# A change to a kernel

A Trainium2 kernel in raw Bass. Each change is traced through the code before it is run; then its result is given, and at the end why.

## The inputs

From the reference program:

~~~python
D_MODEL = 1024
BATCH = 1
SEQ = 512
DEPTH = 1
D_MIX = D_MODEL
N_HEADS_A = 8
HEAD_DIM_A = 64
D_A = N_HEADS_A * HEAD_DIM_A
N_IDX_HEADS = 8
IDX_DIM = 32
TOPK_MAX = 256
Q_BLOCK = 128
N_HEADS_M = 4
HEAD_DIM_M = 128
D_M = N_HEADS_M * HEAD_DIM_M
CONV_K = 4
CHUNK = 64
N_GROUPS = 4
EXPERTS_PER_GROUP = 8
N_EXPERTS = N_GROUPS * EXPERTS_PER_GROUP
TOP_K_EXPERTS = 2
D_EXPERT = 256
D_PLE = 256
LN_EPS = 1e-5
NEG_BIG = -1e30
DEEPNORM_ALPHA = (2.0 * DEPTH) ** 0.25
DEEPNORM_BETA = (8.0 * DEPTH) ** -0.25
IN_SPLITS = (D_A, D_A, D_A, N_IDX_HEADS * IDX_DIM, IDX_DIM, N_IDX_HEADS, D_M, D_M, D_M, D_M, N_HEADS_M, N_HEADS_M)
D_IN_PROJ = 3 * D_A + N_IDX_HEADS * IDX_DIM + IDX_DIM + N_IDX_HEADS + 4 * D_M + 2 * N_HEADS_M
kernel_name = 'hymba_dsa_mlstm_hiermoe_deepnorm'
~~~

The reference program's inputs, by name, type and shape:

~~~text
x: float32 [1, 512, 1024]
p: float32 [1, 1, 512, 256]
w_in: float32 [1, 1024, 3888]
b_igate: float32 [1, 4]
b_fgate: float32 [1, 4]
conv_w: float32 [1, 4, 1024]
conv_b: float32 [1, 1024]
gn_w: float32 [1, 512]
w_out: float32 [1, 1024, 1024]
ln1_g: float32 [1, 1024]
ln1_b: float32 [1, 1024]
router_group_w: float32 [1, 1024, 4]
router_group_b: float32 [1, 4]
router_expert_w: float32 [1, 1024, 32]
router_expert_b: float32 [1, 32]
expert_w_gate: float32 [1, 32, 1024, 256]
expert_w_up: float32 [1, 32, 1024, 256]
expert_w_down: float32 [1, 32, 256, 1024]
ln2_g: float32 [1, 1024]
ln2_b: float32 [1, 1024]
ple_gate_w: float32 [1, 1024, 1024]
ple_proj_w: float32 [1, 256, 1024]
~~~

## The kernel

This version passes the check below. Parts that the changes do not touch are left out, as marked.

~~~python
import concourse.bass as bass
from concourse import mybir
from contextlib import ExitStack
F32 = mybir.dt.float32
F32R = mybir.dt.float32r
BF16 = mybir.dt.bfloat16
I32 = mybir.dt.int32
ALU = mybir.AluOpType
ACT = mybir.ActivationFunctionType
AXX = mybir.AxisListType.X
P = 128
SEQ, DM = 512, 1024
NT, NK = SEQ // P, DM // P
# ... lines 14 to 26 left out
PW = NK * P
WIDE = 3 * P
NE, EG, GROUPS = 32, 8, 4
DE = 256
BLOCKS = SEQ // P
GW = 2048
EW = 3 * GW
SLOTS = 4
SEATS = 64
WIDES = 8
ORDER = [0, 1, 2, 3, 4, 8, 9, 5, 10, 11, 6, 12, 13, 7] + list(range(14, NE))
ITEM = [(n, 2 * r + q if r < WIDES else r + WIDES) for n, r in enumerate(ORDER) for q in range(2 if r < WIDES else 1)]
ITEMS = len(ITEM)
# ... lines 40 to 45 stand in the diff
TAKEN = -3.0e38
def hybrid_layer(nc, d, out, x1_dram, pair_dram):
    ctx = ExitStack()
    with ctx:
        def sb(name, shape, dt=F32):
            return ctx.enter_context(nc.sbuf_tensor(name, shape, dt))
        def sem(name):
            return ctx.enter_context(nc.semaphore(name))
        raw = sb("raw", [P, 12 * PW])
        res = sb("res", [P, NT * DM])
        y = sb("y", [P, NT, DM])
        pa = sb("pa", [P, 9536])
# ... lines 58 to 71 left out
        row_got, row_put = sb("row_got", [P, ITEMS], I32), sb("row_put", [P, ITEMS], I32)
        order = sb("order", [P, NE], I32)
        most = sb("most", [P, 1], I32)
        with ExitStack() as shared:
            w_hi = shared.enter_context(nc.sbuf_tensor("w_hi", [P, 6 * PW], F32R))
            w_lo = shared.enter_context(nc.sbuf_tensor("w_lo", [P, 6 * PW], F32R))
            a_hi = shared.enter_context(nc.sbuf_tensor("a_hi", [P, NK, SEQ], F32R))
            a_lo = shared.enter_context(nc.sbuf_tensor("a_lo", [P, NK, SEQ], F32R))
        slots = sb("slots", [P, 12 * PW])
        rows_x = sb("rows_x", [P, 2 * NK * SEQ])
        bank = [ctx.enter_context(nc.psum_tensor(f"bank{i}", [P, 512], F32)) for i in range(8)]
        proj_bank = bank[0:2]
        score_bank = bank[2:4]
        turn_bank, attn_bank = bank[4], bank[5]
        lstm_bank = bank[6:8]
        turned_1 = [bank[4], bank[0], bank[5], bank[1], bank[6], bank[2], bank[7], bank[3]]
        turned_2 = bank[0:4]
        gu_bank = [bank[0], bank[6]]
        index_bank = [bank[2], bank[3], bank[5], bank[7]]
        x_raw = res[:, :].rearrange("p (k t) -> p k t", k=NK)
        RAWS = 2
        wide_raw = raw[:, RAWS * PW:RAWS * PW + NK * WIDE]
        scratch = raw[:, RAWS * PW + NK * WIDE:12 * PW]
        index_hi, index_lo = (m[:, 3 * PW:3 * PW + SMALL * SEQ].rearrange("p (a t) -> p a t", a=SMALL)
                              for m in (w_hi, w_lo))
        at16 = 3 * PW + SMALL * SEQ
        w16_hi, w16_lo = (m[:, at16:at16 + PW].rearrange("p (k c) -> p k c", k=NK) for m in (w_hi, w_lo))
# ... lines 99 to 101 left out
        SO = [None, 0, 256, 640]
# ... lines 103 to 118 left out
        def take(n):
            at[0] += n
            return pa[:, at[0] - n:at[0]]
# ... lines 122 to 136 left out
        row_inv = small[:, 16:24].rearrange("p (t h) -> p t h", h=2)
        best = small[:, 24:48].rearrange("p (b n) -> p b n", b=3)
        den = small[:, 48:52]
        den_inv = small[:, 52:56]
        stats = small[:, 56:80].rearrange("p (s c) -> p s c", s=NT)
# ... lines 142 to 148 stand in the diff
        r_bias = take(36)
        one_g, eq_g, dif_g = [take(NT * GROUPS).rearrange("p (t g) -> p t g", t=NT) for _ in range(3)]
        one_e = [take(NT * EG).rearrange("p (t e) -> p t e", t=NT) for _ in range(2)]
        e_log, eq_e = [take(NT * EG).rearrange("p (t e) -> p t e", t=NT) for _ in range(2)]
        picked = take(NT * NE).rearrange("p (t e g) -> p t e g", t=NT, e=EG)
# ... lines 154 to 163 left out
        token, tile_256, col_key, sort_base, half_row = take(1), take(2 * NT), take(ITEMS), take(NE), take(1)
# ... lines 165 to 173 left out
        y_flat = y[:, :, :].rearrange("p t c -> p (t c)")
        HD = DM // 2
        x_got = [y_flat[:, i * HD:(i + 1) * HD] for i in range(4)]
        xt = [rows_x[:, i * HD:(i + 1) * HD] for i in range(2)]
        y_out = [rows_x[:, (2 + i) * HD:(3 + i) * HD] for i in range(4)]
        ht = rows_x[:, 6 * HD:6 * HD + P]
        spare = 6 * HD + P
# ... lines 181 to 186 stand in the diff
            return raw[:, 2 * GW + t * 2 * DM:2 * GW + (t + 1) * 2 * DM].rearrange("p (k c) -> p k c", k=2)
        wr_raw = y_flat[:, GW + 1024:GW + 1024 + NK * 36].rearrange("p (k c) -> p k c", k=NK)
        stat8 = small[:, 0:48].rearrange("p (t c) -> p t c", t=NT)
        mv8 = small[:, 48:56].rearrange("p (t c) -> p t c", t=NT)
# ... lines 191 to 196 stand in the diff
        s_x = [sem(f"s_x{c}") for c in range(4)]
        s_const = sem("s_const")
        s_w16 = sem("s_w16")
        s_raw = [sem(f"s_raw{i}") for i in range(RAWS)]
        s_xhi, s_xlo = sem("s_xhi"), sem("s_xlo")
# ... lines 202 to 222 left out
        s_quarter = [sem(f"s_quarter{q}") for q in range(4)]
# ... lines 224 to 230 left out
        s_x1t, s_x1hi, s_x1lo = sem("s_x1t"), sem("s_x1hi"), sem("s_x1lo")
        s_rc = sem("s_rc")
        s_wr, s_wrs, s_rp, s_rt, s_ra = sem("s_wr"), sem("s_wrs"), sem("s_rp"), sem("s_rt"), sem("s_ra")
        s_rb = sem("s_rb")
# ... lines 235 to 241 stand in the diff
        s_put = [sem(f"s_put{a}") for a in range(4)]
        s_block = sem("s_block")
        s_xt, s_xv = sem("s_xt"), sem("s_xv")
        s_silu, s_h, s_th, s_ht = sem("s_silu"), sem("s_h"), sem("s_th"), sem("s_ht")
# ... lines 246 to 252 stand in the diff
        UNIT = [(3 - i % 3, i % 4 + 4 * (i // 12)) for i in range(3 * HI_)]
        def kind(n):
            return (None, n) if n < SMALL else ((n - SMALL) // STEPS, (n - SMALL) % STEPS)
        def step_no(g, j):
            return SMALL + g * STEPS + j
# ... lines 258 to 269 left out
        def group(m, q):
            return m[:, q * GW:(q + 1) * GW].rearrange("p (u c) -> p u c", u=4)
        OSLOT = [1, 2, 0, 1]
        ORAW = [0, GW, 8192, 8192 + GW]
# ... lines 274 to 276 left out
        def expert_blocks(eng, run):
            run(0, 0, 0)
            fullest = eng.value_load(most[0:1, 0:1], min_val=0, max_val=SEQ)
            with eng.If(fullest > P):
                with eng.Fori(1, SEQ // SEATS) as b:
                    run(b, b * NE + ITEMS - NE, b * NE - NE)
        def wait_count(eng, sem_, value):
            if isinstance(value, int) and value <= 0:
                return
            eng.wait_ge(sem_, value)
            if not isinstance(value, int) and eng in (nc.sync, nc.gpsimd):
                eng.sem_inc(s_idle, 1)
# ... lines 289 to 295 stand in the diff
            for e in range(SLOTS):
                step(e, e, e)
            with eng.Fori(1, NE // SLOTS - 1) as i:
                for s in range(SLOTS):
                    step(SLOTS * i + s, s, None)
            for e in range(NE - SLOTS, NE):
                step(e, e % SLOTS, e)
        block = ctx.enter_context(nc.Block())
        @block.sync
        def _(sp):
            for c in range(4):
                sp.dma_start(x_raw[:, 2 * c:2 * c + 2, :], d["xT"][:, 2 * c:2 * c + 2, :]).then_inc(s_x[c], 16)
                if c == 0:
                    sp.dma_start(raw[:, 0:PW], d["w_in"][0, :, :]).then_inc(s_raw[0], 16)
# ... lines 310 to 313 left out
            for i in range(1, NPIECE):
# ... lines 315 to 317 left out
                sp.dma_start(raw[:, r * PW:(r + 1) * PW], d["w_in"][i, :, :]).then_inc(s_raw[r], 16)
# ... lines 319 to 327 left out
            for q in range(4):
                sp.dma_start(raw[:, ORAW[q]:ORAW[q] + GW], d["w_out"][OUT_Q[q], :, :]).then_inc(s_quarter[q], 16)
# ... lines 330 to 338 left out
            def load(e, s, q):
                src = d["w_exp"][bass.ds(e, 1), :, q * GW:(q + 1) * GW].rearrange("a p c -> p (a c)")
                sp.dma_start(pieces[s][q], src).then_inc(s_ew[s][q], 16)
            def first_items():
                sp.wait_ge(s_olo, 2)
                for q in range(3):
                    load(0, 0, q)
                for q in range(3):
                    if q:
                        sp.wait_ge(s_olo, 2 + q)
                    load(1, 1, q)
# ... lines 350 to 353 left out
                for s in (2, 3):
                    for q in range(2):
                        load(s, s, q)
                sp.wait_ge(s_rp, 2)
                for s in (2, 3):
                    load(s, s, 2)
                sp.dma_start(ln_g, d["ln2_g"].partition_broadcast(P)).then_inc(s_lnw2, 16)
                sp.dma_start(ln_b, d["ln2_b"].partition_broadcast(P)).then_inc(s_lnw2, 16)
                sp.dma_start(p_raw, d["pT"]).then_inc(s_pr, 16)
                sp.dma_start(proj_raw, d["ple_proj"]).then_inc(s_pw, 16)
                sp.wait_ge(s_rows, 3)
                before = None
                for n in range(SLOTS, NE):
                    e = sp.value_load(order[0:1, ORDER[n]:ORDER[n] + 1], min_val=0, max_val=NE - 1)
                    for q in range(2):
                        if n >= RINGS:
                            sp.wait_ge(s_gu, 2 * LAST[n - RINGS] + q + 1)
                        load(e, n % RINGS, q)
                    if n > RINGS:
                        sp.wait_ge(s_dn, LAST[n - RINGS - 1] + 1)
                    if n > SLOTS:
                        load(before, (n - 1) % RINGS, 2)
# ... lines 376 to 420 stand in the diff
            g = nc.gpsimd
            g.memset(w_hi[:, at16:at16 + PW].bitcast(F32), 0.0).then_inc(s_pad, 1)
            g.memset(w_lo[:, at16:at16 + PW].bitcast(F32), 0.0).then_inc(s_pad, 1)
            g.memset(ident[:, :], 0.0).then_inc(s_setup, 1)
# ... lines 425 to 443 left out
            def split(i):
                pool.wait_ge(s_whi, i + 1)
                r = i % RAWS
                g.tensor_tensor(ring(w_lo, i), raw[:, r * PW:(r + 1) * PW], ring(w_hi, i).bitcast(F32),
                                ALU.subtract).then_inc(s_wlo, 1)
            def split_wide(grp):
                pool.wait_ge(s_widehi, grp + 1)
                g.tensor_tensor(wide(w_lo), wide_raw, wide(w_hi).bitcast(F32), ALU.subtract).then_inc(s_widelo, 1)
# ... lines 452 to 481 left out
            def split_out(q):
                pool.wait_ge(s_ohi, q + 1)
                g.tensor_tensor(group(w_lo, OSLOT[q]), raw[:, ORAW[q]:ORAW[q] + GW].rearrange("p (u c) -> p u c", u=4),
                                group(w_hi, OSLOT[q]).bitcast(F32), ALU.subtract).then_inc(s_olo, 1)
# ... lines 486 to 497 left out
            g.iota(col_key[:, 0:FIXED].rearrange("p (e q) -> p e q", q=2), pattern=[[EG, SLOTS], [1, 2]], base=0,
                   channel_multiplier=0, **flags).then_inc(s_rc, 1)
            for e in range(SLOTS):
                g.memset(sort_base[:, e:e + 1], float(NE - 1 - e + (SLOTS - e) * 2 ** 15)).then_inc(s_rc, 1)
            g.iota(sort_base[:, SLOTS:NE], pattern=[[-1, NE - SLOTS]], base=NE - 1 - SLOTS, channel_multiplier=0,
# ... lines 503 to 521 left out
            def scatter(T, s, c):
                wait_count(pool, s_outa, T + 1)
                g.indirect_dma_start(out=pair_halves,
                                     out_offset=bass.IndirectOffsetOnAxis(ap=row_put[:, c:c + 1], axis=0),
                                     in_=y_out[s], in_offset=None,
                                     bounds_check=4 * SEQ - 1, oob_is_err=False).then_inc(s_put[s], 16)
            def run(b, base, first):
# ... lines 529 to 544 left out
                        scatter(base + i - 1, (i - 1) % 4, column[i - 1])
                scatter(base + items - 1, (items - 1) % 4, column[items - 1])
                for s in range(4):
                    wait_count(pool, s_got[s], 4 * (base + items))
                for s in range(4):
# ... lines 550 to 566 stand in the diff
            def round_piece(i):
                if i >= RING:
                    act.wait_ge(s_proj, step_of(i - RING) + 1)
                r = i % RAWS
                act.wait_ge(s_raw[r], 16 * (i // RAWS + 1))
                a.activation(ring(w_hi, i), raw[:, r * PW:(r + 1) * PW], ACT.Copy).then_inc(s_whi, 1)
            def round_wide(grp):
# ... lines 574 to 576 left out
                a.activation(wide(w_hi), wide_raw, ACT.Copy).then_inc(s_widehi, 1)
            def evacuate(n):
                act.wait_ge(s_proj, n + 1)
                grp, j = kind(n)
                src = proj_bank[n % 2]
                if grp is None:
                    a.activation(index_hi[:, j, :], src[:, :], ACT.Copy).then_inc(s_evac, 1)
                    return
                par = grp % 2
                if j == 0:
# ... lines 587 to 590 left out
                    a.activation(q_t[:, par, :], src[:, :], ACT.Identity, scale=q_scale[:, grp:grp + 1])\
                        .then_inc(s_evac, 1)
                elif j == 1:
                    a.activation(k_t[:, par, :], src[:, :], ACT.Copy).then_inc(s_evac, 1)
                elif j < TALL:
                    if grp >= 1:
                        act.wait_ge(s_cacc, 8 * grp)
                    a.activation(pre[:, j - 2, 3:515], src[:, :], ACT.Copy).then_inc(s_evac, 1)
                else:
# ... lines 600 to 604 left out
                    a.activation(v_a[:, par, t, :], src[:, 0:P], ACT.Copy)
                    a.activation(v_m[:, par, t, 0:P], src[:, P:2 * P], ACT.Copy)
                    a.activation(o_m[:, par, t, :], src[:, 2 * P:WIDE], ACT.Tanh, scale=0.5).then_inc(s_evac, 1)
# ... lines 608 to 635 left out
            def lstm_hidden(h):
# ... lines 637 to 639 left out
                for half in range(2):
                    a.activation(hidden[:, 2 * half:2 * half + 2, :],
                                 lstm_bank[half][:, 0:258].rearrange("p (s c) -> p s c", s=2), ACT.Copy)\
# ... lines 643 to 664 left out
            def round_x(c):
                act.wait_ge(s_x[c], 16)
                a.activation(a_hi[:, 2 * c:2 * c + 2, :], x_raw[:, 2 * c:2 * c + 2, :], ACT.Copy).then_inc(s_xhi, 1)
# ... lines 668 to 674 left out
            a.activation(w16_hi.rearrange("p k (g c) -> p k g c", g=4)[:, :, :, 0:4],
                         w16.rearrange("p k (g c) -> p k g c", g=4), ACT.Copy).then_inc(s_w16s, 1)
# ... lines 677 to 693 left out
            def round_out(q):
                act.wait_ge(s_quarter[q], 16)
# ... lines 696 to 699 left out
                a.activation(group(w_hi, OSLOT[q]), raw[:, ORAW[q]:ORAW[q] + GW].rearrange("p (u c) -> p u c", u=4),
                             ACT.Copy).then_inc(s_ohi, 1)
            for j in range(NG):
                work(NG, j)
                for i in (2 * j, 2 * j + 1):
# ... lines 705 to 707 left out
                    a.activation(a_hi[:, TURNS[i], :], proj_bank[i % 2][:, :], ACT.Copy).then_inc(s_yhi, 1)
# ... lines 709 to 712 left out
            a.activation(w_hi[:, WR_AT:3 * GW], wr_raw.rearrange("p k c -> p (k c)"), ACT.Copy).then_inc(s_wrs, 1)
            def copy_logits(half):
                act.wait_ge(s_rp, half + 1)
                c = slice(half * 2 * P, (half + 1) * 2 * P)
                a.activation(logit_rows[:, c], bank[4][0:36, c], ACT.Copy).then_inc(s_ra, 1)
            for u in range(2 * NT):
                t, half = u // 2, u % 2
                act.wait_ge(s_x1t, u + 1)
                a.activation(a_hi[:, 4 * half:4 * half + 4, t * P:(t + 1) * P],
                             turned_1[u][:, :].rearrange("p (k c) -> p k c", k=4), ACT.Copy).then_inc(s_x1hi, 1)
                if u == 5:
                    copy_logits(0)
            copy_logits(1)
            act.wait_ge(s_rt, RT_GROUP)
            a.activation(dif_g, dif_g, ACT.Exp).then_inc(s_ra, 1)
            act.wait_ge(s_rt, RT_SECOND)
# ... lines 729 to 735 stand in the diff
                wait_count(act, s_h, T)
                a.activation(silu_g, gu_bank[par][:, 0:P], ACT.Silu).then_inc(s_silu, 1)
            def put_out(T, s):
# ... lines 739 to 744 stand in the diff
                        silu(T, T % 2)
# ... lines 746 to 751 stand in the diff
                    if known != 0:
                        put_out(base + e - 1, (s - 1) % 4)
# ... lines 754 to 776 stand in the diff
                    round_gate(2)
                act.wait_ge(s_x2t, u + 1)
                a.activation(a_hi[:, 4 * half:4 * half + 4, t * P:(t + 1) * P],
                             turned_2[u % 4][:, :].rearrange("p (k c) -> p k c", k=4), ACT.Copy).then_inc(s_x2hi, 1)
            round_gate(3)
# ... lines 782 to 789 stand in the diff
            for c in range(4):
                dve.wait_ge(s_xhi, c + 1)
                v.tensor_tensor(a_lo[:, 2 * c:2 * c + 2, :], x_raw[:, 2 * c:2 * c + 2, :],
                                a_hi[:, 2 * c:2 * c + 2, :].bitcast(F32), ALU.subtract).then_inc(s_xlo, 1)
            dve.wait_ge(s_w16s, 1)
            w16_parts = [m.rearrange("p k (g c) -> p k g c", g=4)[:, :, :, 0:4] for m in (w16_lo, w16_hi)]
            v.tensor_tensor(w16_parts[0], w16.rearrange("p k (g c) -> p k g c", g=4), w16_parts[1].bitcast(F32),
                            ALU.subtract).then_inc(s_w16s, 1)
            def index_low(n):
                dve.wait_ge(s_evac, n + 1)
                v.tensor_tensor(index_lo[:, n, :], proj_bank[n % 2][:, :], index_hi[:, n, :].bitcast(F32),
                                ALU.subtract).then_inc(s_ilo, 1)
# ... lines 802 to 821 left out
            def gate_rows():
                dve.wait_ge(s_row_a, 2)
                v.scalar_tensor_tensor(out=f_row, in0=f_row, scalar=0.0, in1=c_row, op0=ALU.min,
                                       op1=ALU.subtract).then_inc(s_row_v, 1)
# ... lines 826 to 828 left out
                v.tensor_tensor(i_row, i_row, c_row, ALU.subtract).then_inc(s_row_v, 1)
# ... lines 830 to 852 left out
            def top_keys():
                dve.wait_ge(s_fut, 3)
                n = 0
                for r in range(TOPK // 8):
                    for b in range(1, NT):
                        src = (score if r == 0 else left)[:, SO[b]:SO[b] + (b + 1) * P]
                        if r:
                            dve.wait_ge(s_top, 6 * (r - 1) + 3 + b)
                        v.max(best[:, b - 1, :], src).then_inc(s_top, 1)
                    for b in range(1, NT):
                        src = (score if r == 0 else left)[:, SO[b]:SO[b] + (b + 1) * P]
                        dve.wait_ge(s_top, 6 * r + b)
                        v.match_replace(left[:, SO[b]:SO[b] + (b + 1) * P], best[:, b - 1, :], src, TAKEN)\
# ... lines 866 to 884 left out
            def mask_scores(g, u):
# ... lines 886 to 890 left out
                v.tensor_tensor_reduce(out=masked[:, U % 2, 0:n], in0=score_bank[U % 2][:, 0:n],
                                       in1=mdist[:, MO[b]:MO[b] + n], scale=1.0, scalar=-3.0e38,
                                       op0=ALU.subtract, op1=ALU.max,
# ... lines 894 to 949 left out
            def lstm_out(h):
# ... lines 951 to 978 left out
                for t in range(NT):
                    step(v.tensor_scalar(hid[:, t, :], hid[:, t, :], mean_var[:, t, 0:1], rstd[:, t:t + 1],
                                         ALU.subtract, ALU.mult))
# ... lines 982 to 1018 left out
            for j in range(NG):
                work(NG, j)
                for i in (2 * j, 2 * j + 1):
# ... lines 1022 to 1025 left out
                    v.tensor_tensor(a_lo[:, k, :], proj_bank[i % 2][:, :], a_hi[:, k, :].bitcast(F32),
                                    ALU.subtract).then_inc(s_ylo, 1)
            def residual(t, half):
                r = mine[:, t, half * 512:(half + 1) * 512]
                v.scalar_tensor_tensor(out=r, in0=r, scalar=ALPHA, in1=bank[4 * (1 - half) + t][:, :],
# ... lines 1031 to 1039 left out
            def norm_apply(t, done):
                m = mine[:, t, :]
                v.scalar_tensor_tensor(out=m, in0=m, scalar=mv8[:, t, 0:1], in1=ln_g, op0=ALU.subtract,
# ... lines 1043 to 1046 left out
            def turned_low(u, banks, hi, lo):
                t, half = u // 2, u % 2
                dve.wait_ge(hi, u + 1)
                v.tensor_tensor(a_lo[:, 4 * half:4 * half + 4, t * P:(t + 1) * P],
                                banks[u % len(banks)][:, :].rearrange("p (k c) -> p k c", k=4),
                                a_hi[:, 4 * half:4 * half + 4, t * P:(t + 1) * P].bitcast(F32), ALU.subtract)\
                    .then_inc(lo, 1)
            def norm_tiles(prepare, ready, done, weights, banks, hi, lo):
                for t in range(NT + 1):
                    if t < NT:
                        prepare(t)
                    if t:
                        if t == 1:
                            dve.wait_ge(weights, 32)
# ... lines 1061 to 1068 left out
            v.tensor_tensor(w_lo[:, WR_AT:3 * GW], wr_raw.rearrange("p k c -> p (k c)"),
                            w_hi[:, WR_AT:3 * GW].bitcast(F32), ALU.subtract).then_inc(s_wrs, 1)
# ... lines 1071 to 1102 left out
            step(v.tensor_tensor(logit, bank[0][:, 0:NT * 36].rearrange("p (t c) -> p t c", t=NT),
# ... lines 1104 to 1107 left out
            step(v.tensor_tensor(dif_g, g_logit, spread(col[0], GROUPS), ALU.subtract))
# ... lines 1109 to 1123 left out
            step(v.tensor_tensor(col[5], col[0], col[2], ALU.subtract))
# ... lines 1125 to 1143 left out
            places_of = bank[6][:, 0:NT * NE].rearrange("p (t e) -> p t e", t=NT)
# ... lines 1145 to 1174 left out
            def rows(c0, c1):
                count = c1 - c0
                low, high = bank[7][:, 0:count], bank[7][:, count:2 * count]
# ... lines 1178 to 1193 left out
            counts = bank[6][:, NT * NE:(NT + 1) * NE]
# ... lines 1195 to 1197 left out
            for r in range(NE // 8):
                settle()
                src = sort_left if r else sort_key
                step(v.max(sorted_key[:, 8 * r:8 * r + 8], src))
                if r < NE // 8 - 1:
                    settle()
                    step(v.match_replace(sort_left, sorted_key[:, 8 * r:8 * r + 8], src, -1.0))
# ... lines 1205 to 1214 left out
            step(v.tensor_tensor(col_key[:, FIXED:2 * WIDES].rearrange("p (e q) -> p e q", q=2),
                                 order_8[:, SLOTS:WIDES].unsqueeze(2).broadcast_to([P, WIDES - SLOTS, 2]),
                                 col_key[:, 0:2].unsqueeze(1).broadcast_to([P, WIDES - SLOTS, 2]), ALU.add))
            step(v.tensor_copy(col_key[:, 2 * WIDES:ITEMS], order_8[:, WIDES:NE]))
            settle()
            columns(FIXED, ITEMS)
            values(found, NE)
            dve.wait_ge(s_tabp, 2)
            rows(FIXED, ITEMS)
# ... lines 1224 to 1236 left out
            def tokens(T, par):
                dve.wait_ge(s_xt, T + 1)
                wait_count(dve, s_gu, 2 * T - 2)
                v.tensor_copy(xt[par], bank[2 + par][:, :]).then_inc(s_xv, 1)
            def copy_hidden(T):
                dve.wait_ge(s_th, T + 1)
                v.tensor_copy(ht, bank[1][:, 0:P]).then_inc(s_ht, 1)
# ... lines 1244 to 1247 left out
            def run(b, base, first):
                if isinstance(b, int):
                    tokens(0, 0)
                    for T in range(ITEMS):
                        if T:
                            copy_hidden(T - 1)
                        if T + 1 < ITEMS:
# ... lines 1255 to 1260 stand in the diff
                def step(e, s, known):
                    if known != 0:
                        copy_hidden(base + e - 1)
                    if known != NE - 1:
                        tokens(base + e + 1, 1 - s % 2)
                    product(base + e, s % 2)
# ... lines 1267 to 1276 stand in the diff
                dve.wait_ge(s_pair[t], 16)
                for k in range(2):
                    dve.wait_ge(s_r2, NT + 2 * t + k)
                    v.scalar_tensor_tensor(out=mine[:, t, :], in0=pair_of(t)[:, k, :], scalar=gate_w[k][:, t:t + 1],
# ... lines 1281 to 1285 left out
            norm_tiles(expert_sum, s_rs2, s_ln2, s_lnw2, turned_2, s_x2hi, s_x2lo)
            dve.wait_ge(s_ghi, 4)
            v.tensor_tensor(group(w_lo, OSLOT[3]), y_flat[:, GW:2 * GW].rearrange("p (u c) -> p u c", u=4),
                            group(w_hi, OSLOT[3]).bitcast(F32), ALU.subtract).then_inc(s_glo3, 1)
# ... lines 1290 to 1296 stand in the diff
        @block.tensor
        def _(pe):
            t_ = nc.tensor
            def three(o, lh, ll, rh, rl, first, last):
                t_.matmul(o, lh, rh, start=first, stop=False)
                t_.matmul(o, lh, rl, start=False, stop=False)
                return t_.matmul(o, ll, rh, start=False, stop=last)
            def project(n):
# ... lines 1305 to 1311 left out
                if i is not None:
                    pe.wait_ge(s_wlo, i + 1)
                    wh, wl = (ring(m, i).rearrange("p (k c) -> p k c", k=NK) for m in (w_hi, w_lo))
                    for k in range(NK):
                        if n == 0 and k % 2 == 0:
                            pe.wait_ge(s_xlo, k // 2 + 1)
                        mm = three(o[:, :], wh[:, k, :], wl[:, k, :], a_hi[:, k, :], a_lo[:, k, :],
                                   k == 0, k == NK - 1)
                else:
                    pe.wait_ge(s_widelo, grp + 1)
                    wh, wl = (wide(m).rearrange("p (k c) -> p k c", k=NK) for m in (w_hi, w_lo))
                    t = j - TALL
                    for k in range(NK):
                        mm = three(o[:, 0:WIDE], a_hi[:, k, t * P:(t + 1) * P], a_lo[:, k, t * P:(t + 1) * P],
                                   wh[:, k, :], wl[:, k, :], k == 0, k == NK - 1)
                mm.then_inc(s_proj, 1)
            def gates_a():
                pe.wait_ge(s_w16s, 2)
                for k in range(NK):
                    mm = three(lstm_bank[0][:, :], w16_hi[:, k, :], w16_lo[:, k, :], a_hi[:, k, :], a_lo[:, k, :],
                               k == 0, k == NK - 1)
                mm.then_inc(s_gate_p, 1)
            def gates_turn():
                pe.wait_ge(s_setup, 16)
                pe.wait_ge(s_gate_e, 1)
                for t in range(NT):
                    mm = t_.transpose(turn_bank[:, t * WIDX:(t + 1) * WIDX], w_rows[:, t * P:(t + 1) * P],
                                      ident[0:WIDX, 0:WIDX])
                mm.then_inc(s_row_p, 1)
            def gates_b():
                pe.wait_ge(s_row_v, 10)
                for t in range(NT):
                    mm = t_.transpose(lstm_bank[0][:, t * HM:(t + 1) * HM], i_row[:, t * P:(t + 1) * P],
# ... lines 1345 to 1347 left out
                for t in range(NT):
                    mm = t_.transpose(lstm_bank[0][:, 16 + t * HM:16 + (t + 1) * HM], g_row[:, t * P:(t + 1) * P],
                                      ident[0:HM, 0:HM])
                mm.then_inc(s_col_p, 1)
            def index_scores():
                pe.wait_ge(s_ilo, SMALL)
                for first in range(0, 3 * HI_, 4):
                    for part in range(3):
                        for n in range(first, first + 4):
# ... lines 1357 to 1362 left out
                            mm = t_.matmul(index_bank[n % 4][:, 0:(b + 1) * P], q, k, start=part == 0, stop=part == 2)
                            if part == 2:
                                mm.then_inc(s_idx, 1)
            def qk(g, u):
# ... lines 1367 to 1374 left out
                t_.matmul(score_bank[U % 2][:, 0:(b + 1) * P], q_t[rows, g % 2, b * P:(b + 1) * P],
                          k_t[rows, g % 2, 0:(b + 1) * P], start=True, stop=True).then_inc(s_qk, 1)
            def turn(g, u):
# ... lines 1378 to 1381 left out
                for s in range(b + 1):
                    mm = t_.transpose(turn_bank[:, s * P:(s + 1) * P], prob[:, U % 2, s * P:(s + 1) * P], ident[:, :])
                mm.then_inc(s_turn, 1)
            def pv(g, u):
# ... lines 1386 to 1392 left out
                for s in range(b + 1):
                    mm = t_.matmul(o, prob_t[:, U % 2, s * P:(s + 1) * P], v_a[:, g % 2, s, hh * DA:(hh + 1) * DA],
                                   start=s == 0, stop=s == b)
                mm.then_inc(s_pv, 1)
            def lstm_broadcast(h):
# ... lines 1398 to 1401 left out
                t_.matmul(lstm_bank[1][:, :], sel_head[:, h, :], nega_row, start=True, stop=True).then_inc(s_gbc, 1)
            def lstm_qk(h, b):
# ... lines 1404 to 1411 left out
                t_.matmul(lstm_bank[b % 2][:, 0:SEQ - b * P], qk_m[:, 1, b * P:(b + 1) * P], qk_m[:, 0, b * P:SEQ],
                          start=True, stop=True).then_inc(s_mqk, 1)
            def lstm_num(h):
                pe.wait_ge(s_mw, 4 * (h + 1))
                pe.wait_ge(s_evac, step_no(h, STEPS - 1) + 1)
                for t in range(NT):
                    o = lstm_bank[t // 2][:, (t % 2) * 129:(t % 2 + 1) * 129]
                    for s in range(t + 1):
                        mm = t_.matmul(o, weight[:, LO_[s] + (t - s) * P:LO_[s] + (t - s + 1) * P],
# ... lines 1421 to 1456 left out
            def turn_y(i):
# ... lines 1458 to 1461 left out
                for t in range(NT):
                    mm = t_.transpose(proj_bank[i % 2][:, t * P:(t + 1) * P], y[:, t, k * P:(k + 1) * P], ident[:, :])
# ... lines 1464 to 1469 left out
            def token_major(q, t, place):
                o = bank[4 + t if q < 2 else t]
                wh, wl = group(w_hi, OSLOT[place]), group(w_lo, OSLOT[place])
                for kk in range(4):
                    k = 4 * (q % 2) + kk
                    mm = three(o[:, :], a_hi[:, k, t * P:(t + 1) * P], a_lo[:, k, t * P:(t + 1) * P],
# ... lines 1476 to 1496 left out
            def turn_tile(t, banks, done, low):
                for half in range(2):
# ... lines 1499 to 1501 left out
                    for k in range(4):
                        mm = t_.transpose(banks[u % len(banks)][:, k * P:(k + 1) * P],
                                          mine[:, t, (4 * half + k) * P:(4 * half + k + 1) * P], ident[:, :])
                    mm.then_inc(done, 1)
            wr_hi = w_hi[:, WR_AT:3 * GW].rearrange("p (k c) -> p k c", k=NK)
            wr_lo = w_lo[:, WR_AT:3 * GW].rearrange("p (k c) -> p k c", k=NK)
            def route(half):
                pe.wait_ge(s_x1lo, 4 * half + 4)
                c = slice(half * 2 * P, (half + 1) * 2 * P)
                for k in range(NK):
                    mm = three(bank[4][0:36, c], wr_hi[:, k, :], wr_lo[:, k, :], a_hi[:, k, c], a_lo[:, k, c],
                               k == 0, k == NK - 1)
                mm.then_inc(s_rp, 1)
            def turn_logits(half):
                pe.wait_ge(s_ra, half + 1)
                for t in (2 * half, 2 * half + 1):
                    mm = t_.transpose(bank[0][:, t * 36:(t + 1) * 36], logit_rows[:, t * P:(t + 1) * P],
# ... lines 1519 to 1530 left out
            def places():
                pe.wait_ge(s_cho, 1)
                pe.wait_ge(s_rc, 15)
                for t in range(NT):
                    for s in range(t + 1):
                        t_.matmul(bank[6][:, t * NE:(t + 1) * NE], tri[:, :] if s == t else ones[:, :], chosen[:, s, :],
                                  start=s == 0, stop=s == t)
                for s in range(NT):
                    mm = t_.matmul(bank[6][:, NT * NE:(NT + 1) * NE], ones[:, :], chosen[:, s, :], start=s == 0,
# ... lines 1540 to 1542 left out
            def tables(ready, count):
                pe.wait_ge(s_tb, ready)
                for kt in range(2 * NT):
                    for first in (0, SEATS):
                        mm = t_.matmul(bank[7][first:first + SEATS, 0:2 * count], seat[:, kt, :],
                                       vals[:, kt, 0:2 * count], start=kt == 0, stop=kt == 2 * NT - 1)
                mm.then_inc(s_tabp, 1)
            def turn_tokens(T, s):
                pe.wait_ge(s_got[s], arrived(T, s, 4))
                for c in range(4):
                    mm = t_.transpose(bank[2 + s % 2][:, c * P:(c + 1) * P], x_got[s][:, c * P:(c + 1) * P], ident[:, :])
                mm.then_inc(s_xt, 1)
            def gate_up(T, par, full, s):
                pe.wait_ge(s_xv, T + 1)
                for q in range(2):
                    pe.wait_ge(s_ew[s][q], full)
                    for c in range(4):
                        at_ = c * P + q * SEATS
                        for f in range(2):
                            mm = t_.matmul(gu_bank[par][f * SEATS:(f + 1) * SEATS, 0:2 * P], xt[par][:, at_:at_ + SEATS],
                                           expert_rows(s, q)[:, c, f * 2 * P:(f + 1) * 2 * P],
                                           start=q == 0 and c == 0, stop=q == 1 and c == 3)
                    mm.then_inc(s_gu, 1)
            def turn_hidden(T):
                pe.wait_ge(s_h, T + 1)
                t_.transpose(bank[1][:, 0:P], h_buf, ident[:, :]).then_inc(s_th, 1)
            def down(T, par, full, s):
                pe.wait_ge(s_ht, T + 1)
                pe.wait_ge(s_ew[s][2], full)
                wait_count(pe, s_outa, T - 1)
                for f in range(2):
                    for half in range(2):
                        mm = t_.matmul(bank[4 + par][half * SEATS:(half + 1) * SEATS, :], ht[:, f * SEATS:(f + 1) * SEATS],
                                       expert_rows(s, 2)[:, 2 * half + f, :], start=f == 0, stop=f == 1)
                mm.then_inc(s_dn, 1)
            def run(b, base, first):
                if isinstance(b, int):
# ... lines 1580 to 1582 left out
                    for T in range(ITEMS):
                        n = ITEM[T][0]
                        gate_up(T, T % 2, landed(n), n % RINGS)
                        if T:
                            turn_hidden(T - 1)
                        if T + 1 < ITEMS:
                            turn_tokens(T + 1, (T + 1) % 4)
                        if T:
                            n = ITEM[T - 1][0]
                            down(T - 1, (T - 1) % 2, landed(n), n % RINGS)
                    turn_hidden(ITEMS - 1)
                    down(ITEMS - 1, (ITEMS - 1) % 2, landed(NE - 1), (NE - 1) % RINGS)
                    return
# ... lines 1596 to 1621 stand in the diff
                pe.wait_ge(s_x2lo, 2 * t + 2)
                for q in (2 * half, 2 * half + 1):
                    pe.wait_ge(*((s_glo, q + 1) if q < 3 else (s_glo3, 1)))
                    mm = token_major(q, t, q)
                mm.then_inc(s_gt, 1)
# ... lines 1627 to 1634 left out
def layout(x, p, w_in, b_igate, b_fgate, conv_w, conv_b, gn_w, w_out, ln1_g, ln1_b, router_group_w, router_group_b,
# ... lines 1636 to 1644 left out
    def experts(gate, up, down):
        gu = np.stack([w.reshape(NE, NK, P, 2, P) for w in (gate, up)], axis=4).transpose(0, 2, 1, 3, 4, 5)
        dn = down.reshape(NE, 2, P, 2, 512).transpose(0, 2, 3, 1, 4)
        return np.concatenate([gu.reshape(NE, P, 2 * GW), dn.reshape(NE, P, GW)], axis=2)
# ... lines 1649 to 1651 left out
    pieces = [qi[:, 0:P], qi[:, P:2 * P], np.concatenate([ki] * 4, axis=1)]
    for g in range(NG):
        pieces += [m[:, g * P:(g + 1) * P] for m in (qa, ka, qm, km)]
    wides = [np.concatenate([m[:, g * P:(g + 1) * P] for m in (va, vm, om)], axis=1) for g in range(NG)]
    cw, cb = np.asarray(conv_w)[0], np.asarray(conv_b)[0]
    return {
        "xT": rows(np.asarray(x)[0].T),
        "w_in": np.stack([rows(w).reshape(P, PW) for w in pieces]),
# ... lines 1660 to 1668 left out
        "ple_gate": halves(np.asarray(ple_gate_w)[0], 2),
        "ple_proj": halves(np.asarray(ple_proj_w)[0], 1).transpose(1, 0, 2).reshape(P, GW),
# ... lines 1671 to 1676 left out
def kernel(**inputs):
# ... lines 1678 to 1687 left out
    out = nc.dram_tensor("out_dram", (SEQ, DM), _mybir.dt.float32, kind="ExternalOutput").ap()
    x1 = nc.dram_tensor("x1_dram", (SEQ, DM), _mybir.dt.float32, kind="Internal").ap()
    pairs = nc.dram_tensor("pair_dram", (2 * SEQ, DM), _mybir.dt.float32, kind="Internal").ap()
    hybrid_layer(nc, views, out, x1, pairs)
    r = _run(nc, [arrays], core_ids=[0])
    return r.results[0]["out_dram"].reshape(1, SEQ, DM)
~~~

## The check

Each version is built for the chip and then run in the instruction-level simulator with its race detector on. The run must end, and the outputs must be finite and agree with the reference within bounds. A version can fail by a data race, a semaphore race, a deadlock, NaN or inf, wrong values, a read of memory that it has not written, or a refusal by the build. The simulator fills memory that was never written with NaN and refuses most reads of bytes that still belong to an earlier tile. The race detector takes semaphore waits and drains, with what follows from them, as order. Queue order serves between TensorE's matmuls and transposes, except in the row-tile case below; on another engine it does not order a compute instruction's write after an earlier compute instruction's read, whatever the distance. It also counts as data races, when nothing orders them, two engines on one PSUM bank and 32-partition quadrant, reads included; two matmuls from different row tiles of one tiling mode into one bank and quadrant; and two Pool instructions in which different Q7 cores both read or both write the same 16 partitions, the cores being counted from each operand's start partition. A wait on an engine's compute instruction covers its earlier compute instructions. Most reads of SBUF or PSUM bytes last written under another tensor's name are refused, padding included.

## Change 1, to the kernel above

~~~diff
--- before.py
+++ after.py
@@ -40,6 +40,7 @@
 LAST = [max(i for i in range(ITEMS) if ITEM[i][0] == n) for n in range(NE)]
 FIXED = 2 * SLOTS
 RINGS = 5
+LATER = 2
 USED = [len(range(s, NE, RINGS)) for s in range(RINGS)]
 SKIP = 8192
 BIG = 1.0e30
@@ -142,7 +143,7 @@
         mean_var = small[:, 80:88].rearrange("p (s c) -> p s c", s=NT)
         rstd = small[:, 88:92]
         minus_half = small[:, 92:96]
-        ple = pa[:, 0:4096].rearrange("p (t c) -> p t c", t=NT)
+        ple = raw[:, 0:4096].rearrange("p (t c) -> p t c", t=NT)
         ln_g, ln_b = pa[:, 4096:5120], pa[:, 5120:6144]
         at[0] = 6144
         logit = take(NT * 36).rearrange("p (t c) -> p t c", t=NT)
@@ -181,6 +182,7 @@
         pieces = [[t[:, o + q * GW:o + (q + 1) * GW] for q in range(3)]
                   for t, o in ((raw, 0), (raw, EW), (slots, 0), (slots, EW))]
         pieces.append([rows_x[:, spare:spare + GW], rows_x[:, spare + GW:spare + 2 * GW], y_flat[:, GW:2 * GW]])
+        gate_raw = [pieces[SLOTS][0], pieces[SLOTS][1], y_flat[:, 0:GW], y_flat[:, GW:2 * GW]]
         def expert_rows(s, q):
             return pieces[s][q].rearrange("p (u c) -> p u c", u=4)
         def pair_of(t):
@@ -191,6 +193,7 @@
         rs8 = small[:, 56:60]
         ve8 = small[:, 60:64]
         gate_w = [small[:, 64:68], small[:, 68:72]]
+        sig = pa[:, 0:4096].rearrange("p (t c) -> p t c", t=NT)
         proj_raw = pa[:, 0:GW]
         p_raw = pa[:, GW:GW + 1024].rearrange("p (k t) -> p k t", k=2)
         WR_AT = 3 * GW - NK * 36
@@ -235,7 +238,7 @@
         s_cho, s_pos, s_most = sem("s_cho"), sem("s_pos"), sem("s_most")
         s_tb, s_tabp, s_rows = sem("s_tb"), sem("s_tabp"), sem("s_rows")
         s_pr = sem("s_pr")
-        s_pw, s_phi, s_plo, s_pp, s_pev = sem("s_pw"), sem("s_phi"), sem("s_plo"), sem("s_pp"), sem("s_pev")
+        s_pw, s_pp, s_pev = sem("s_pw"), sem("s_pp"), sem("s_pev")
         s_ew = [[sem(f"s_ew{a}{q}") for q in range(3)] for a in range(SLOTS)] + [s_x[1:4]]
         s_gu, s_dn = sem("s_gu"), sem("s_dn")
         s_got = [sem(f"s_got{a}") for a in range(SLOTS)]
@@ -246,7 +249,6 @@
         s_outa = sem("s_outa")
         s_pair = [sem(f"s_pair{t}") for t in range(NT)]
         s_ghi, s_glo, s_glo3, s_gt = sem("s_ghi"), sem("s_glo"), sem("s_glo3"), sem("s_gt")
-        s_landed = sem("s_landed")
         s_r2, s_bn2, s_ve2, s_rs2, s_ln2 = [sem(n) for n in ("s_r2", "s_bn2", "s_ve2", "s_rs2", "s_ln2")]
         s_x2t, s_x2hi, s_x2lo = sem("s_x2t"), sem("s_x2hi"), sem("s_x2lo")
         s_sig, s_mix, s_out = sem("s_sig"), sem("s_mix"), sem("s_out")
@@ -289,7 +291,7 @@
         def landed(n):
             return 16 * (n // RINGS + 1) + (16 if n % RINGS == SLOTS else 0)
         def landed_later(first, e, s):
-            return arrived(first + e, s, SLOTS) + 16 * USED[s]
+            return arrived(first + e, s % LATER, LATER) + 16 * USED[s % LATER]
         def arrived(T, par, ring):
             return 16 // ring * (T - par) + 16
         def block_items(eng, step):
@@ -376,45 +378,49 @@
                     before = e
                 sp.wait_ge(s_dn, LAST[NE - RINGS - 1] + 1)
                 load(before, (NE - 1) % RINGS, 2)
+                for q in range(2):
+                    sp.wait_ge(s_gu, 2 * LAST[NE - 3] + q + 1)
+                    sp.dma_start(gate_raw[q], d["ple_gate"][q, :, :]).then_inc(s_quarter[q], 16)
                 sp.wait_ge(s_gu, 2 * ITEMS)
                 sp.wait_ge(s_dn, ITEMS)
+                for s in range(4):
+                    sp.wait_ge(s_put[s], 4 * ITEMS)
             def run(b, base, first):
                 if isinstance(b, int):
                     first_items()
                     return
-                for s in range(SLOTS):
+                for s in range(LATER):
                     for q in range(3):
                         load(s, s, q)
                 def ahead(e, s, known):
                     for q in range(2):
                         wait_count(sp, s_gu, 2 * (base + e) + q + 1)
-                        load(e + SLOTS, s, q)
+                        load(e + LATER, s, q)
                     if known != 0:
                         wait_count(sp, s_dn, base + e)
-                        load(e + SLOTS - 1, (s - 1) % SLOTS, 2)
-                for e in range(SLOTS):
+                        load(e + LATER - 1, (s - 1) % LATER, 2)
+                for e in range(LATER):
                     ahead(e, e, e)
-                with sp.Fori(1, NE // SLOTS - 1) as i:
-                    for s in range(SLOTS):
-                        ahead(SLOTS * i + s, s, None)
-                wait_count(sp, s_dn, base + NE - SLOTS)
-                load(NE - 1, SLOTS - 1, 2)
+                with sp.Fori(1, NE // LATER - 1) as i:
+                    for s in range(LATER):
+                        ahead(LATER * i + s, s, None)
+                wait_count(sp, s_dn, base + NE - LATER)
+                load(NE - 1, LATER - 1, 2)
                 wait_count(sp, s_gu, 2 * (base + NE))
                 wait_count(sp, s_dn, base + NE)
+                for s in range(4):
+                    wait_count(sp, s_put[s], 4 * (base + NE))
             expert_blocks(sp, run)
-            for q in range(2):
-                sp.dma_start(raw[:, q * GW:(q + 1) * GW], d["ple_gate"][q, :, :]).then_inc(s_quarter[q], 16)
-            sp.wait_ge(s_landed, 1)
             for t in range(NT):
                 sp.dma_start(pair_of(t), pair_dram.rearrange("(k t p) c -> t p k c", k=2, p=P)[t, :, :, :])\
                     .then_inc(s_pair[t], 16)
             for q in range(2, 4):
-                sp.dma_start(y_flat[:, (q - 2) * GW:(q - 1) * GW], d["ple_gate"][q, :, :]).then_inc(s_quarter[q], 16)
+                sp.dma_start(gate_raw[q], d["ple_gate"][q, :, :]).then_inc(s_quarter[q], 16)
             for u in range(2 * NT):
                 half, t = u // NT, u % NT
                 sp.wait_ge(s_mix, 2 * u + 2)
                 sp.dma_start(out[t * P:(t + 1) * P, half * 512:(half + 1) * 512],
-                             raw[:, t * DM + half * 512:t * DM + (half + 1) * 512]).then_inc(s_out, 16)
+                             sig[:, t, half * 512:(half + 1) * 512]).then_inc(s_out, 16)
             sp.wait_ge(s_out, 16 * 2 * NT)
         @block.gpsimd
         def _(pool):
@@ -550,17 +556,11 @@
                     wait_count(pool, s_put[s], 4 * (base + items))
                 g.sem_inc(s_block, 1)
             expert_blocks(pool, run)
-            g.sem_inc(s_landed, 1)
-            def split_gate(q):
-                pool.wait_ge(s_ghi, q + 1)
-                src = raw[:, q * GW:(q + 1) * GW] if q < 2 else y_flat[:, (q - 2) * GW:(q - 1) * GW]
-                g.tensor_tensor(group(w_lo, OSLOT[q]), src.rearrange("p (u c) -> p u c", u=4),
-                                group(w_hi, OSLOT[q]).bitcast(F32), ALU.subtract).then_inc(s_glo, 1)
-            split_gate(0)
-            split_gate(1)
             for t in range(NT):
                 inverse(t, s_ve2, s_rs2)
-            split_gate(2)
+            pool.wait_ge(s_ghi, 3)
+            g.tensor_tensor(group(w_lo, OSLOT[2]), gate_raw[2].rearrange("p (u c) -> p u c", u=4),
+                            group(w_hi, OSLOT[2]).bitcast(F32), ALU.subtract).then_inc(s_glo, 1)
         @block.scalar
         def _(act):
             a = nc.scalar
@@ -729,7 +729,7 @@
             a.activation(col[5], col[5], ACT.Exp).then_inc(s_ra, 1)
             def ple_out(u):
                 act.wait_ge(s_pp, u + 1)
-                a.activation(ple[:, u // 2, (u % 2) * 512:(u % 2 + 1) * 512], bank[u % 4][:, :], ACT.Copy)\
+                a.activation(ple[:, u // 2, (u % 2) * 512:(u % 2 + 1) * 512], bank[u][:, :], ACT.Copy)\
                     .then_inc(s_pev, 1)
             def silu(T, par):
                 act.wait_ge(s_gu, 2 * T + 2)
@@ -739,6 +739,12 @@
                 act.wait_ge(s_dn, T + 1)
                 wait_count(act, s_put[s], arrived(T - 4, s, 4))
                 a.activation(y_out[s], bank[4 + s % 2][:, :], ACT.Copy).then_inc(s_outa, 1)
+            def round_gate(q):
+                act.wait_ge(s_quarter[q], 32)
+                if q == 3:
+                    act.wait_ge(s_gt, NT)
+                a.activation(group(w_hi, OSLOT[q]), gate_raw[q].rearrange("p (u c) -> p u c", u=4), ACT.Copy)\
+                    .then_inc(s_ghi, 1)
             def run(b, base, first):
                 if isinstance(b, int):
                     for T in range(ITEMS):
@@ -746,6 +752,8 @@
                         if T:
                             put_out(T - 1, (T - 1) % 4)
                     put_out(ITEMS - 1, (ITEMS - 1) % 4)
+                    round_gate(0)
+                    round_gate(1)
                     return
                 def step(e, s, known):
                     silu(base + e, s % 2)
@@ -754,23 +762,9 @@
                 block_items(act, step)
                 put_out(base + NE - 1, 3)
             expert_blocks(act, run)
-            def round_gate(q):
-                act.wait_ge(s_quarter[q], 32)
-                if q == 3:
-                    act.wait_ge(s_gt, NT)
-                src = raw[:, q * GW:(q + 1) * GW] if q < 2 else y_flat[:, (q - 2) * GW:(q - 1) * GW]
-                a.activation(group(w_hi, OSLOT[q]), src.rearrange("p (u c) -> p u c", u=4), ACT.Copy)\
-                    .then_inc(s_ghi, 1)
-            act.wait_ge(s_pr, 16)
-            a.activation(a_hi[:, 0:2, :], p_raw, ACT.Copy).then_inc(s_phi, 1)
-            act.wait_ge(s_pw, 16)
-            a.activation(w_hi[:, 0:GW], proj_raw, ACT.Copy).then_inc(s_phi, 1)
-            round_gate(0)
-            act.wait_ge(s_plo, 2)
             for u in range(2 * NT):
-                if u == 4:
-                    round_gate(1)
                 ple_out(u)
+            act.wait_ge(s_glo, 2)
             for u in range(2 * NT):
                 t, half = u // 2, u % 2
                 if u == 4:
@@ -782,8 +776,8 @@
             for u in range(2 * NT):
                 half, t = u // NT, u % NT
                 act.wait_ge(s_gt, u + 1)
-                a.activation(raw[:, t * DM + half * 512:t * DM + (half + 1) * 512],
-                             bank[4 * (1 - half) + t][:, :], ACT.Sigmoid).then_inc(s_sig, 1)
+                a.activation(sig[:, t, half * 512:(half + 1) * 512], bank[4 * (1 - half) + t][:, :], ACT.Sigmoid)\
+                    .then_inc(s_sig, 1)
         @block.vector
         def _(dve):
             v = nc.vector
@@ -1255,6 +1249,10 @@
                             tokens(T + 1, (T + 1) % 2)
                         product(T, T % 2)
                     copy_hidden(ITEMS - 1)
+                    for q in range(2):
+                        dve.wait_ge(s_ghi, q + 1)
+                        v.tensor_tensor(group(w_lo, OSLOT[q]), gate_raw[q].rearrange("p (u c) -> p u c", u=4),
+                                        group(w_hi, OSLOT[q]).bitcast(F32), ALU.subtract).then_inc(s_glo, 1)
                     return
                 later_tables(b)
                 tokens(base, 0)
@@ -1267,10 +1265,6 @@
                 block_items(dve, step)
                 copy_hidden(base + NE - 1)
             expert_blocks(dve, run)
-            dve.wait_ge(s_phi, 1)
-            v.tensor_tensor(a_lo[:, 0:2, :], p_raw, a_hi[:, 0:2, :].bitcast(F32), ALU.subtract).then_inc(s_plo, 1)
-            dve.wait_ge(s_phi, 2)
-            v.tensor_tensor(w_lo[:, 0:GW], proj_raw, w_hi[:, 0:GW].bitcast(F32), ALU.subtract).then_inc(s_plo, 1)
             for t in range(NT):
                 v.tensor_scalar(mine[:, t, :], mine[:, t, :], ALPHA, None, ALU.mult).then_inc(s_r2, 1)
             def expert_sum(t):
@@ -1290,7 +1284,7 @@
             for u in range(2 * NT):
                 half, t = u // NT, u % NT
                 dve.wait_ge(s_sig, u + 1)
-                o = raw[:, t * DM + half * 512:t * DM + (half + 1) * 512]
+                o = sig[:, t, half * 512:(half + 1) * 512]
                 v.tensor_tensor(o, o, ple[:, t, half * 512:(half + 1) * 512], ALU.mult).then_inc(s_mix, 1)
                 dve.wait_ge(s_mix, 2 * u + 1)
                 v.tensor_tensor(o, o, mine[:, t, half * 512:(half + 1) * 512], ALU.add).then_inc(s_mix, 1)
@@ -1596,26 +1590,25 @@
                 tables(TB_FIXED + TB_REST + TB_BLOCK * (b - 1) + 4, NE)
                 turn_tokens(base, 0)
                 def step(e, s, known):
-                    gate_up(base + e, s % 2, landed_later(first, e, s), s)
+                    gate_up(base + e, s % 2, landed_later(first, e, s), s % LATER)
                     if known != 0:
                         turn_hidden(base + e - 1)
                     if known != NE - 1:
                         turn_tokens(base + e + 1, (s + 1) % 4)
                     if known != 0:
-                        down(base + e - 1, 1 - s % 2, landed_later(first, e - 1, (s - 1) % SLOTS), (s - 1) % SLOTS)
+                        down(base + e - 1, 1 - s % 2, landed_later(first, e - 1, (s - 1) % SLOTS), (s - 1) % LATER)
                 block_items(pe, step)
                 turn_hidden(base + NE - 1)
-                down(base + NE - 1, 1, landed_later(first, NE - 1, SLOTS - 1), SLOTS - 1)
+                down(base + NE - 1, 1, landed_later(first, NE - 1, SLOTS - 1), LATER - 1)
             expert_blocks(pe, run)
-            pe.wait_ge(s_plo, 2)
+            pe.wait_ge(s_pr, 16)
+            pe.wait_ge(s_pw, 16)
+            weights = proj_raw.rearrange("p (u c) -> p u c", u=4)
             for u in range(2 * NT):
                 t, half = u // 2, u % 2
-                if u >= 4:
-                    pe.wait_ge(s_pev, u - 3)
                 for k in range(2):
-                    mm = three(bank[u % 4][:, :], a_hi[:, k, t * P:(t + 1) * P], a_lo[:, k, t * P:(t + 1) * P],
-                               group(w_hi, 0)[:, 2 * half + k, :], group(w_lo, 0)[:, 2 * half + k, :],
-                               k == 0, k == 1)
+                    mm = t_.matmul(bank[u][:, :], p_raw[:, k, t * P:(t + 1) * P], weights[:, 2 * half + k, :],
+                                   start=k == 0, stop=k == 1)
                 mm.then_inc(s_pp, 1)
             pe.wait_ge(s_pev, 2 * NT)
             def gate_half(t, half):
~~~

### Trace

1. The diff, hunk by hunk.
- `LATER = 2`: ring depth for the later blocks.
- `ple` moves to `raw[:, 0:4096]`.
- `gate_raw`: two pieces of slot 4 in `rows_x`, two halves of `y_flat`.
- `sig = pa[:, 0:4096]` is new.
- `s_phi`, `s_plo`, `s_landed` go.
- `landed_later`: period 2.
- SP: gate quarters 0 and 1 load inside block 0; `s_put` waits added; later blocks use slots 0 and 1; output leaves from `sig`.
- Pool: only quarter 2's split remains.
- ScalarE: `ple_out` reads `bank[u]`; `round_gate` moves, with 0 and 1 at the end of block 0; rounding of p and proj removed.
- VectorE: splits of quarters 0 and 1 at the end of block 0; p and proj splits removed.
- TensorE: slot index `% LATER`; ple matmuls take raw fp32 and write `bank[u]`, u = 0..7, with no `s_plo` wait and no `s_pev` wait in the loop.

2. Item numbers. `WIDES = 8` gives 16 items for n = 0..7 and 24 more, so ITEMS = 40. LAST[29] = 37, LAST[26] = 34.

3. Does the early gate load overwrite a live slot 4? Slot 4 serves n = 4, 9, ..., 29. SP waits `s_gu >= 2*37+q+1`, 75 and 76, which item 37's two increments reach. No n = 34 exists, so pieces 0 and 1 are free by then. Before it, SP waits `s_dn >= 35` and loads n = 31's last piece, so TensorE can reach item 37. No hang there.

4. Aliases. `w_hi`, `w_lo`, `a_hi`, `a_lo` leave their stack before `slots` and `rows_x` are made, and the sizes match: `slots` (12288) covers `w_hi` and `w_lo`, and `rows_x` (8192) covers `a_hi` and `a_lo`. Gate quarters 0 and 1 go to groups 1 and 2 of `w_hi` and `w_lo`, which are pieces 1 and 2 of slots 2 and 3. Can block 0 still be reading those? `put_out(39)` holds `act.wait_ge(s_dn, T + 1)` with 40 before `round_gate(0)`, and the VectorE split follows `s_ghi`. Later blocks load only slots 0 and 1, in `raw`, so the rounded weights survive them.

5. Later-block counts. At b = 1, first = 0: e = 0 needs 16 + 16*7 = 128, after USED[0] = 7 loads. e = 2 needs 8*2+16+112 = 144, the second reload. e = 31 needs 8*30+16+112 = 368, sixteen reloads of slot 1. At b = 2, first = 32 gives 272+112, a seventeenth load. SP's `Fori(1, 15)` runs e = 2..29 and loads up to 31; the final `load(31, 1, 2)` waits for base+30 downs. The counts agree.

6. `s_put`: 40 items over four semaphores, 10 scatters of 16 each, 160 = 4*40. For b = 1, 4*72 = 288, 18 scatters. This replaces `s_landed`, and the loads of `pair_of(t)` follow on SP. `gate_raw[2]` is `x_got`; SP's `s_gu >= 80` covers every `turn_tokens` read.

7. `s_glo` now has two incrementing engines. Can pool's increment meet a wait meant for VectorE? Pool waits `s_ghi >= 3`; ScalarE makes that in `round_gate(2)` at u = 4, after `act.wait_ge(s_glo, 2)`. The third increment is ordered behind the first two.

8. `a_hi` and `a_lo` overwrite `gate_raw[0]` and `gate_raw[1]`. ScalarE's wait on `s_glo >= 2` covers VectorE's reads, and through `s_ghi` its own. VectorE's `a_lo` writes wait on `s_x2hi`. The scatters' reads of `y_out` end before `s_pair`, hence before `s_x2t`.

9. `ple` over slot 0 pieces 0 and 1, `raw[0:4096]`: `ple_out` waits on `s_pp`, a TensorE increment after all `gate_up` reads. `pair_of` starts at 4096, so there is no overlap. `sig` covers `proj_raw` and `p_raw`, and its first write waits on `s_gt`, which follows the ple matmuls. Both ple operands are fp32 in SBUF with 512 columns into one bank, which is legal. `s_pr` and `s_pw` replace the removed waits for data arrival.

10. What else did the removed waits order? The old loop wrote `bank[u % 4]`, banks 0 to 3 only. The new one writes `mm = t_.matmul(bank[u][:, :], ...)` up to bank 7. Last readers of each bank in block 0:
- bank 0 and bank 6: gate/up, read by silu and the product; `turn_hidden(39)` waits `s_h >= 40`.
- bank 1: `copy_hidden(39)`; `down(39)` waits `s_ht >= 40`.
- banks 2 and 3: `tokens`; `gate_up(39)` waits `s_xv >= 40`.
- bank 7: routing tables, read long before the items.
- banks 4 and 5: `a.activation(y_out[s], bank[4 + s % 2][:, :], ACT.Copy).then_inc(s_outa, 1)`.

11. Is TensorE behind those last reads of banks 4 and 5? `down(T)` holds `wait_count(pe, s_outa, T - 1)`. At T = 39 that is `s_outa >= 38`, covering `put_out(0)` to `put_out(37)`. `put_out(38)` has s = 2 and reads bank 4; `put_out(39)` has s = 3 and reads bank 5. Neither is covered.

12. Could another wait cover them? ScalarE issues `silu(39)` before `put_out(38)`, so `s_h >= 40` reaches only as far as `put_out(37)`. After `down(39)` come `return`, the `most` test, `pe.wait_ge(s_pr, 16)` and `pe.wait_ge(s_pw, 16)`, both on early DMAs, then the loop. `s_pev` is waited on only after u = 7. So no line separates `put_out(39)`'s read of bank 5, which starts only at `s_dn >= 40`, from the u = 5 matmul with `start=True`. Bank 4 stands the same against `put_out(38)`.

13. The later-block path: its last `down(base + 31)` waits `s_outa >= base + 30`, again leaving two `put_out` reads, of banks 4 and 5, unordered. The finding holds on either branch. The Trainium skill's PSUM page says that two engines on one bank and quadrant at once are a collision which the hardware does not arbitrate; its rule is to guard them with semaphores.

14. After that, ScalarE's copies to `y_out` could also carry ple values, but this is only a consequence. The remaining gate loop still has `pe.wait_ge(s_pev, 2 * NT)` ahead of it.

15. Weighing: slot reuse, aliases and counts hold. The ple matmuls of u = 4 and 5 write banks that ScalarE may still be reading for the last two items, and no wait on `s_outa` lies between. The absent order is there on every schedule, so the forecast is a data race on a PSUM bank, met before any comparison of values.

Verdict before the run: it fails with a data race (chance of passing: 5 in 100).

### Result

The version failed with a data race.

~~~text
PsumBankConflict: PSUM bank conflict (core 0): PE WRITE(bank4) and the earlier Activation READ(bank4) both use PSUM bank 4, partitions 0-31, and nothing orders them: the earlier instruction is Activation instruction #278 and engine PE is only synchronized with Activation instructions through #277.
Prior Instruction I-2730 : ACT Activation wait:S[s_put2]>=144 out=[dt.float32@rows_x_set+2048:[[8192, 128], [1, 512]]] in=[dt.float32@bank4_set:[[512, 128], [1, 512]], 0, 1, 0] func=ActivationFunctionType.Copy  update:S[s_outa]++1
Current Instruction I-8620 :  PE Matmult out=[dt.float32@bank4_set:[[512, 128], [1, 512]]] in=[dt.float32@pa_set:[[9536, 128], [1, 512]], dt.float32@pa_set+2304:[[9536, 128], [1, 128]]] start_tensor_calc=True stop_tensor_calc=False tile_size=(128, 128) tile_position=(0, 0) 
~~~

## Trying a fix

Step 11 found this fault: Activation #278, waiting `s_put2 >= 144`, is `put_out(38)`'s bank 4 read; PE's write at `pa_set+2304` is u = 4, t = 2. Both paths need their final `s_outa` count, 40 or `base + NE`, so the waits go inside `run`.

~~~diff
--- before.py
+++ after.py
@@ -1587,4 +1587,5 @@
                     turn_hidden(ITEMS - 1)
                     down(ITEMS - 1, (ITEMS - 1) % 2, landed(NE - 1), (NE - 1) % RINGS)
+                    wait_count(pe, s_outa, ITEMS)
                     return
                 tables(TB_FIXED + TB_REST + TB_BLOCK * (b - 1) + 4, NE)
@@ -1601,4 +1602,5 @@
                 turn_hidden(base + NE - 1)
                 down(base + NE - 1, 1, landed_later(first, NE - 1, SLOTS - 1), LATER - 1)
+                wait_count(pe, s_outa, base + NE)
             expert_blocks(pe, run)
             pe.wait_ge(s_pr, 16)
~~~

The final count on either path covers the last reads of banks 4 and 5, before any ple matmul. `put_out` needs only `s_dn`, already issued by TensorE, and older scatters on `s_put`, so the new waits close no cycle. The later count is `base + NE`, one per item. The remaining risk is a second fault among the moved gate buffers or left-out lines; the printed aliases and counts seem ordered, so passing is likely. Chance of passing: 86 in 100.

The patched version passed the check.

The run confirms that the block 0 race is gone, though the patched version was not run on a chip. The patch cures the fault. In the message `pa_set+2304` is an input of the u = 4 matmul, not where it writes: its output is bank 4. Both waits sit in `run`, so ple matmuls u = 0 to 3, on banks 0 to 3, wait as well: overlap given up. The message's pair shows the later blocks skipped, so the second wait rests on the code.

## Why change 1 failed

The Trainium skill's PSUM page decides it: two engines on one bank and quadrant need a semaphore between them. On the chip an actual overlap raises `PSUM_COLLISION` and mostly spoils the read. Before the change the lines were protected twice: ple stayed in banks 0 to 3, and `s_plo` followed ScalarE's `s_phi` copies, issued after the last `put_out`.

The trace in hindsight. The forecast was right; steps 10 to 12 decided it.

Step 2 is false in "16 items for n = 0..7": by `ORDER`, the wide ones are n = 0 to 4, 7, 10 and 13. The total of 40, LAST[29] = 37 and LAST[26] = 34 still hold.

Step 10 asked what the removed waits ordered but answered with banks alone; the `s_phi` to `s_plo` chain also covered the `put_out` reads.

Step 12 rested on partly left-out `product` lines; #277 agrees with it. Step 13's later-block pair was not run; the second wait of the patched version covers it. The passing run shows no fault in block 0's slots and counts in the simulator; step 5's later-block counts it did not exercise.

To carry over. When a change moves matmul outputs to other PSUM banks or drops a wait, find each bank's last read or write on another engine and check that TensorE's waits cover it, directly or through a third engine. A lagged wait such as `T - 1` leaves the last items uncovered after the loop unless another wait covers them.
